# A change to a kernel

A Trainium2 kernel in raw Bass. Each change is traced through the code before it is run; then its result is given, and at the end why.

## The inputs

From the reference program:

~~~python
D_MODEL = 1024
BATCH = 1
SEQ = 256
DEPTH = 2
CHUNK = 64
Q_BLOCK = 128
D_FF = 2816
EPS = 1e-6
MLA_HEADS = 8
MLA_NOPE = 64
MLA_ROPE = 32
MLA_QK = MLA_NOPE + MLA_ROPE
MLA_V = 64
Q_LORA = 256
KV_LORA = 128
ROPE_BASE = 10000.0
RWKV_HEADS = 8
RWKV_HEAD = 64
RWKV_W = RWKV_HEADS * RWKV_HEAD
DECAY_LORA = 64
A_LORA = 64
GATE_LORA = 160
GN_EPS = 64e-5
MLA_W = MLA_HEADS * MLA_V
MIX_W = MLA_W + RWKV_W
MLA_IN = Q_LORA + KV_LORA + MLA_ROPE
RWKV_SIZES = (RWKV_W, DECAY_LORA, RWKV_W, RWKV_W, A_LORA, GATE_LORA)
RWKV_IN = sum(RWKV_SIZES)
N_IN = MLA_IN + RWKV_IN
kernel_name = 'hybrid_mla_rwkv7_macaron_encoder'
f32 = jnp.float32
_drawn_inputs = setup_inputs
def setup_inputs(seed: int = 0) -> dict:
    key = jax.random.key(seed)
    ks = jax.random.split(key, 40)
    cnt = [0]
    L = DEPTH
    def nxt():
        kk = ks[cnt[0]]
        cnt[0] += 1
        return kk
    def nrm(shape, scale):
        return jax.random.normal(nxt(), shape, jnp.float32) * scale
    def gain(shape):
        return 1.0 + nrm(shape, 0.05)
    def unif(shape, lo, hi):
        return jax.random.uniform(nxt(), shape, jnp.float32, lo, hi)
    return {
        'x': nrm((BATCH, SEQ, D_MODEL), 1.0),
        'ffn1_norm': gain((L, D_MODEL)),
        'ffn1_w_gate': nrm((L, D_MODEL, D_FF), D_MODEL ** -0.5),
        'ffn1_w_up': nrm((L, D_MODEL, D_FF), D_MODEL ** -0.5),
        'ffn1_w_down': nrm((L, D_FF, D_MODEL), D_FF ** -0.5),
        'mix_norm': gain((L, D_MODEL)),
        'w_in': nrm((L, D_MODEL, N_IN), D_MODEL ** -0.5),
        'q_lat_norm': gain((L, Q_LORA)),
        'w_q_up': nrm((L, Q_LORA, MLA_HEADS * MLA_QK), Q_LORA ** -0.5),
        'kv_lat_norm': gain((L, KV_LORA)),
        'w_kv_up': nrm((L, KV_LORA, MLA_HEADS * (MLA_NOPE + MLA_V)), KV_LORA ** -0.5),
        'q_norm': gain((L, MLA_QK)),
        'k_norm': gain((L, MLA_QK)),
        'shift_mu': unif((L, RWKV_IN), 0.0, 1.0),
        'w0': unif((L, RWKV_W), -4.0, 0.0),
        'w2': nrm((L, DECAY_LORA, RWKV_W), 0.5 * DECAY_LORA ** -0.5),
        'a0': nrm((L, RWKV_W), 0.1),
        'a2': nrm((L, A_LORA, RWKV_W), A_LORA ** -0.5),
        'g2': nrm((L, GATE_LORA, RWKV_W), GATE_LORA ** -0.5),
        'k_k': 0.85 + nrm((L, RWKV_W), 0.05),
        'k_a': gain((L, RWKV_W)),
        'r_k': nrm((L, RWKV_HEADS, RWKV_HEAD), 0.1),
        'gn_gain': gain((L, RWKV_W)),
        'gn_bias': nrm((L, RWKV_W), 0.02),
        'out_norm_mla': gain((L, MLA_W)),
        'out_norm_rwkv': gain((L, RWKV_W)),
        'w_out': nrm((L, MIX_W, D_MODEL), MIX_W ** -0.5),
        'ffn2_norm': gain((L, D_MODEL)),
        'ffn2_w_gate': nrm((L, D_MODEL, D_FF), D_MODEL ** -0.5),
        'ffn2_w_up': nrm((L, D_MODEL, D_FF), D_MODEL ** -0.5),
        'ffn2_w_down': nrm((L, D_FF, D_MODEL), D_FF ** -0.5),
    }
def setup_inputs(seed=0):
    import zlib
    import numpy as np
    out = dict(_drawn_inputs(seed))
    spreads = {}
    factors = {'k_k': 2.86, 'gn_bias': 3.239, 'ffn2_norm': 2.701}
    for name, (base, spread) in spreads.items():
        noise = np.random.default_rng([zlib.crc32(name.encode()), seed]).standard_normal(out[name].shape)
        drawn = base * np.exp(spread * noise) if base else spread * noise
        out[name] = __import__('jax').numpy.asarray(drawn.astype(out[name].dtype))
    for name, factor in factors.items():
        out[name] = (out[name] * factor).astype(out[name].dtype)
    return out
~~~

## The kernel

This version passes the check below. Parts that the changes do not touch are left out, as marked.

~~~python
from contextlib import ExitStack
import numpy as np
import concourse.bass as bass
from concourse import mybir
F32 = mybir.dt.float32
F32R = mybir.dt.float32r
BF16 = mybir.dt.bfloat16
I32 = mybir.dt.int32
ALU = mybir.AluOpType
ACT = mybir.ActivationFunctionType
AX_X = mybir.AxisListType.X
P = 128
SEQ, D, DEPTH, F = 256, 1024, 2, 2816
DT, FT = D // P, F // P
H, NOPE, ROPE, DV = 8, 64, 32, 64
QK = NOPE + ROPE
QL, KVL = 256, 128
RW, HEAD, C = 512, 64, 64
NC = SEQ // C
HP = RW // P
# ... lines 21 to 23 left out
O_WL = O_R + RW
O_K = O_WL + 64
O_V = O_K + RW
O_AL = O_V + RW
# ... lines 28 to 53 left out
for _name, _k in [("ident", 128), ("ones", 128), ("onesbd", 128), ("meanbd", 128), ("eyes", 64), ("upper", 128),
# ... lines 55 to 58 left out
def shape_constants():
# ... lines 60 to 68 left out
    put("onesbd", same)
# ... lines 70 to 87 left out
        self.sem, self.names, self.n = sem, names, 0
        assert len(set(names)) == len(names)
    def at(self, rnd, name):
        return rnd * len(self.names) + (self.names.index(name) + 1)
    def step(self, name):
        assert self.names[self.n % len(self.names)] == name, (name, self.names[self.n % len(self.names)])
        self.n += 1
        return 1
# ... lines 96 to 127 left out
LO, UP = slice(0, 64), slice(64, 128)
# ... lines 129 to 136 left out
def max_steps(p):
    return [f"mask{p}", f"max{p}", f"nmax{p}"]
def pair(name):
    return [f"{name}_{b}" for b in range(2)]
MIX_V = (["prm1", "prm", "omm", "half_wa", "one_k", "half_k", "qkcol"] + NORM_V
         + ["pr_q0", "pr_q1", "pr_kv"] + tile_steps("gp") + tile_steps("wa", "lat_ms", *newton("lat")) + tile_steps("k0")
         + tile_steps("k1", "lat_n") + tile_steps("k2", "kg", "kr_m", "kr", "lat_lo") + tile_steps("k3", "kv_e")
         + tile_steps("r0", "kkms", *newton("kk"), "kkw", "lc") + tile_steps("r1", "kk", "kk2", "a_c", "b_c") + tile_steps("r2")
         + tile_steps("r3") + tile_steps("v0", "p1a0", "p1a1", "p1_0", "p1_1") + tile_steps("v1")
         + tile_steps("v2", "kmod") + tile_steps("v3", "r_c") + ["pr_g0", "t0_0", "t0_1", "sh_g0"]
         + pair("um1") + ["kss", "qkms"] + newton("qk") + ["rqs", "k_c", "tc1_0"] + pair("br") + ["tc1_1"]
# ... lines 148 to 155 stand in the diff
MIX_A = (NORM_A + ["lat_sq", "mu_gp", "mu_wa", "tanh_w", "mu_k0", "mu_k1", "kpe", "kpsq", "mu_k2", "lat_hi", "tz", "ta",
                   "mu_k3", "lw", "kksq", "kv_e", "mu_r0", "ksq0", "qe0", "qe1", "E", "einv", "mu_r1", "ksq", "qsq0",
# ... lines 158 to 172 stand in the diff
def build(nc, x, par, w, consts, out):
    with ExitStack() as ctx:
        def sb(name, shape, dt=F32):
            return ctx.enter_context(nc.sbuf_tensor(name, shape, dt))
        def sem(name):
            return ctx.enter_context(nc.semaphore(name))
        bank = [ctx.enter_context(nc.psum_tensor(f"bank{i}", [P, 512], F32)) for i in range(8)]
        cst = sb("cst", [P, NCONST])
        rows1 = sb("rows1", [8, P])
        rows = sb("rows", [NROWS - 8, P])
        prm = sb("prm", [P, NROWS])
        omm = sb("omm", [P, MU_N])
        half = sb("half", [P, 17])
        qkgain = sb("qkgain", [P, 2, ROPE])
        qkcol = sb("qkcol", [P, 2])
        xtok = sb("xtok", [P, 2, D])
        xhi = sb("xhi", [P, DT, SEQ], F32R)
        xlo = sb("xlo", [P, DT, SEQ], F32R)
        raw = sb("raw", [P, RING, 1024])
        whi = sb("whi", [P, RING, 1024], F32R)
        wlo = sb("wlo", [P, RING, 1024], F32R)
        hhi = sb("hhi", [P, 2, SEQ], F32R)
        hlo = sb("hlo", [P, 2, SEQ], F32R)
        root = sb("root", [P, 3, 32])
        R = sb("R", [P, SEQ])
# ... lines 198 to 203 stand in the diff
        lora = sb("lora", [P, 3, SEQ])
        kpe = sb("kpe", [P, 2, ROPE])
        kpe_s = sb("kpe_s", [P, 256])
        work = sb("work", [P, 16, 1024])
        gram = sb("gram", [P, 2, 2, G, C])
        tokens = sb("tokens", [P, 3, G, C])
        solved = sb("solved", [P, G, C])
        soft = sb("soft", [P, 3072])
        vals = sb("vals", [P, 1024])
        def unit(i, n=1):
            return work[:, i:i + n, :].rearrange("p u n -> p (u n)")
        def stacks(i):
            return unit(i).rearrange("p (g i) -> p g i", g=G)
        def double(i):
            return unit(i, 2).rearrange("p (g s i) -> p g s i", g=G, s=2)
# ... lines 219 to 225 stand in the diff
        b_tok, k_tok, v_tok = (tokens[:, i] for i in range(3))
        tC, pC, uC = stacks(6), stacks(7), stacks(1)
        rec = unit(3).rearrange("p (s h i) -> p s h i", s=4, h=HP)
        yT, yN, ysc = unit(6), unit(5), unit(14)
        lat = unit(14)[:, 0:768].rearrange("p (t n) -> p t n", t=3)
        lat_sq = unit(15)[:, 0:768].rearrange("p (t n) -> p t n", t=3)
        qk = soft[:].rearrange("p (s g d) -> p s g d", s=2, g=2 * H)
        early = tokens[:].rearrange("p a g c -> p (a g c)")
        junk = early.rearrange("p (s g d) -> p s g d", s=2, g=2 * H)
        turning = [unit(3)[:, 256 * i:256 * (i + 1)].rearrange("p (t h d) -> p t h d", t=2, h=H) for i in range(4)]
        kpe_g, kpe_r, kpe_m = (kpe_s[:, 64 * i:64 * i + 64] for i in range(3))
        kpe_m2 = kpe_s[:, 192:256]
        qkT = [[unit(u).rearrange("p (h n) -> p h n", h=4) for u in us] for us in ((4, 5), (8, 0))]
        V = vals[:].rearrange("p (t h d) -> p t h d", t=2, h=H)
        prob = soft[:].rearrange("p (h k) -> p h k", h=H)
        probT = [unit(u)[:, 512 * i:512 * (i + 1)] for u in (4, 8, 0) for i in range(2)]
        ymla = unit(9).rearrange("p (t n) -> p t n", t=2)
        rqs = stat[:, 40:56]
        xlat = [sb(f"xlat{i}", [P, 3, SEQ], F32R) for i in range(2)]
        scrap2 = unit(1)
        xsq = unit(3, 2).rearrange("p (t n) -> p t n", t=2)
        ft = unit(5).rearrange("p (s n) -> p s n", n=SEQ)
        gs = unit(6)[:, 0:512].rearrange("p (s n) -> p s n", n=SEQ)
        def con(name):
            lo, hi = CONST[name]
            return cst[:, lo:hi]
        ident = con("ident")
# ... lines 253 to 257 left out
        raw_in = [sem(f"raw_in{i}") for i in range(RING)]
        hi_ready = sem("hi_ready")
        lo_ready = sem("lo_ready")
        w_used = sem("w_used")
        x_ready = sem("x_ready")
        tanh_done, hhi_done, hlo_done = sem("tanh_done"), sem("hhi_done"), sem("hlo_done")
        h_steps = sem("h_steps")
        once = sem("once")
        x_turned, out_done = sem("x_turned"), sem("out_done")
        ffn_dve, ffn_act, ffn_pe = Steps(sem("ffn_dve"), NORM_V), Steps(sem("ffn_act"),
                                                                        NORM_A), Steps(sem("ffn_pe"),
# ... lines 269 to 275 stand in the diff
            return phase * 4 + (i + 1)
        def mixed(l, name):
            return mix_block(l, name).number + (RING + 1)
        def x_quarter(i):
            return xtok[:, i % 2, 512 * (i // 2):512 * (i // 2 + 1)]
        def turn_bank(phase, t):
            b = ((5, 6, 7, 0), (4, 5, 6, 7), (0, 1, 2, 3))[phase % 3][t // 2]
            return bank[b][:, SEQ * (t % 2):SEQ * (t % 2 + 1)]
        def tile_done(l, which, kind, f):
            return ffn_block(l, which, kind, f).number + (RING + 1)
        block = ctx.enter_context(nc.Block())
        @block.gpsimd
        def _(pool):
            pool.memset(zeros[:], 0.0).then_inc(once, 1)
# ... lines 290 to 295 stand in the diff
        def _(sp):
            sp.dma_start(cst[:], consts).then_inc(const_in, 16)
            for i in range(4):
                tok, d = P * (i % 2), 512 * (i // 2)
                sp.dma_start(x_quarter(i), x[0, tok:tok + P, d:d + 512]).then_inc(x_in[i // 2], 16)
            def load(b, dst, src):
                sp.wait_ge(lo_ready, b.number + 1)
                sp.dma_start(dst, src).then_inc(raw_in[b.slot], 16)
            def columns(src, l, first, n=P):
                return src[bass.ds(l, 1), :, bass.ds(first, n)].rearrange("a (t p) n -> p (a t) n", p=P)
            def in_slot(b, n=P):
                return raw[:, b.slot, 0:DT * n].rearrange("p (t n) -> p t n", t=DT)
            def parameter_rows(l):
                sp.wait_ge(once, ONCE)
# ... lines 310 to 341 left out
            for l in range(DEPTH):
# ... lines 343 to 349 left out
                for name in MIX_BLOCKS:
# ... lines 351 to 355 left out
                    elif name == "gp":
# ... lines 357 to 361 left out
                        sp.dma_start(g2a, flat("g2", l, 0, P)).then_inc(small_in, 16)
                        sp.dma_start(g2b[64:96, :], flat("g2", l, P, GLORA)).then_inc(small_in, 16)
# ... lines 364 to 385 left out
        def _(act):
            def split(b, width=1024, halves=None):
# ... lines 388 to 391 left out
                nc.scalar.activation(whi[:, b.slot, 0:width], raw[:, b.slot, 0:width],
                                     ACT.Copy).then_inc(hi_ready, 1)
            def norm(st, phase, gain, between):
# ... lines 395 to 401 left out
                for i in range(4):
                    act.wait_ge(x_turned, turned(phase, i))
                    for t in (2 * i, 2 * i + 1):
                        ins = nc.scalar.activation(xhi[:, t, :], turn_bank(phase, t), ACT.Copy, scale=col(gain, t))
# ... lines 406 to 410 left out
            def ffn(l, which):
# ... lines 412 to 425 left out
                def down(f, parity):
# ... lines 427 to 434 left out
                    nc.scalar.activation(hhi[:, parity, :], ft[:, 2 + parity, :], ACT.Copy).then_inc(hhi_done, 1)
                ffn_order(act, gate, up, down)
            def mixing(l):
# ... lines 438 to 441 left out
                def mu(t):
                    i = RW_TILES.index(t) % 2
                    act.wait_ge(mix_dve.sem, mix_dve.at(l, f"pr_{t}"))
                    nc.scalar.activation(shift[:, i, 1:SEQ + 1], scaled[:, i, :], ACT.Copy,
# ... lines 446 to 472 left out
                nc.scalar.activation(lora[LO, 0, :], lora[LO, 0, :],
# ... lines 474 to 477 left out
                nc.scalar.activation(kpe[:].rearrange("p t n -> p (t n)"), bank[6][:, 0:2 * ROPE],
                                     ACT.Copy).then_inc(mix_act.sem, mix_act.step("kpe"))
# ... lines 480 to 486 left out
                nc.scalar.activation(xlat[0][:], lat, ACT.Copy).then_inc(mix_act.sem, mix_act.step("lat_hi"))
                for nm, b0, dst in (("z", 4, zl), ("a", 6, ta)):
# ... lines 489 to 497 left out
                nc.scalar.activation(zl, zl, ACT.Identity, bias=half[:, 16:17],
                                     scale=-DECAY / 2).then_inc(mix_act.sem, mix_act.step("lw"))
                act.wait_ge(mix_dve.sem, mix_dve.at(l, "sh_k3"))
                for j in range(4):
                    ins = nc.scalar.activation(sc[:, SEQ * j:SEQ * (j + 1)], kT[:, SEQ * j:SEQ * (j + 1)], ACT.Square,
# ... lines 503 to 506 left out
                for j in range(2):
# ... lines 508 to 510 left out
                    nc.scalar.activation(qk[:, 1, h0:h0 + 4, 0:NOPE], kv[:, :, 0:NOPE], ACT.Copy)
                    ins = nc.scalar.activation(V[:, t, 4 * hf:4 * hf + 4, :], kv[:, :, NOPE:], ACT.Copy)
# ... lines 513 to 516 left out
                for hf in range(2):
                    ahead(14 + hf)
                    act.wait_ge(w_used, mixed(l, f"qup{hf}"))
                    for t in range(2):
                        h0 = H * t + 4 * hf
                        ins = nc.scalar.activation(qk[:, 0, h0:h0 + 4, :],
                                                   bank[4 + 2 * t + hf][:, 0:384].rearrange("p (h d) -> p h d", h=4),
                                                   ACT.Copy)
                    ins.then_inc(mix_act.sem, mix_act.step(f"qe{hf}"))
                act.wait_ge(mix_dve.sem, mix_dve.at(l, "lc"))
                lc_g = lc.rearrange("p (g i) -> p g i", g=G)
                nc.scalar.activation(E[:, :, 1:C + 1], lc_g, ACT.Exp).then_inc(mix_act.sem, mix_act.step("E"))
                nc.scalar.activation(einv, lc, ACT.Exp, scale=-1.0).then_inc(mix_act.sem, mix_act.step("einv"))
# ... lines 530 to 537 left out
                act.wait_ge(mix_act.sem, mix_act.at(l, "ta"))
                for j in range(4):
                    ins = nc.scalar.activation(kf[:, SEQ * j:SEQ * (j + 1)], ta[:, SEQ * j:SEQ * (j + 1)], ACT.Identity,
# ... lines 541 to 543 left out
                for b in range(2):
                    act.wait_ge(mix_pe.sem, mix_pe.at(l, f"gb{b}"))
                    nc.scalar.activation(M1[:, 8 * b:8 * b + 8, 0, :], bank[4 + b][:].rearrange("p (g i) -> p g i", g=8),
                                         ACT.Copy).then_inc(mix_act.sem, mix_act.step(f"m1_{b}"))
# ... lines 548 to 553 left out
                nc.scalar.activation(lora[:, 1, :], lora[:, 1, :], ACT.Tanh, scale=0.5)
                nc.scalar.activation(lora[64:96, 2, :], lora[64:96, 2, :], ACT.Tanh,
                                     scale=0.5).then_inc(mix_act.sem, mix_act.step("gs0"))
                def kept_p(k):
                    for b in range(2):
                        act.wait_ge(mix_pe.sem, mix_pe.at(l, f"p{k}_{b}"))
                        dst = solved[:, 8 * b:8 * b + 8, :] if k == LEVELS else pC[:, 8 * b:8 * b + 8, :]
                        nc.scalar.activation(dst, bank[2 + b][:].rearrange("p (g i) -> p g i", g=8),
                                             ACT.Copy).then_inc(mix_act.sem, mix_act.step(f"pc{k}_{b}"))
                def kept_tokens(name, dst):
                    for b in range(2):
                        act.wait_ge(mix_pe.sem, mix_pe.at(l, f"{name}_{b}"))
                        nc.scalar.activation(dst[:, 8 * b:8 * b + 8, :], bank[6 + b][:].rearrange("p (g i) -> p g i", g=8),
                                             ACT.Copy).then_inc(mix_act.sem, mix_act.step(f"{name}_{b}"))
                def kept_qk(m):
                    hq, s = m // 2, m % 2
                    for t in range(2):
                        act.wait_ge(mix_pe.sem, mix_pe.at(l, f"Q{m}_{t}"))
                        nc.scalar.activation(qkT[s][hq][0:QK, :, P * t:P * (t + 1)],
                                             bank[6 + t][0:QK, :].rearrange("p (h n) -> p h n", h=4), ACT.Copy,
                                             scale=qkcol[0:QK, s:s + 1]).then_inc(mix_act.sem, mix_act.step(f"Q{m}_{t}"))
                act.wait_ge(mix_act.sem, mix_act.at(l, "qsq"))
                kept_tokens("tb", b_tok)
                kept_tokens("tv", v_tok)
                kept_p(1)
                kept_tokens("tk", k_tok)
                kept_p(2)
                kept_p(3)
                act.wait_ge(mix_dve.sem, mix_dve.at(l, "k_c"))
                kept_qk(0)
                kept_qk(1)
                kept_p(4)
                act.wait_ge(mix_dve.sem, mix_dve.at(l, "rk"))
# ... lines 587 to 596 stand in the diff
                kept_gate(0)
# ... lines 598 to 604 stand in the diff
                nc.scalar.activation(ysc, yT, ACT.Square).then_inc(mix_act.sem, mix_act.step("gsq"))
                kept_prob(3)
                kept_prob(4)
                kept_prob(5)
                for i in range(2):
                    act.wait_ge(mix_pe.sem, mix_pe.at(l, f"yT{i}"))
                    for f in (2 * i, 2 * i + 1):
                        nc.scalar.activation(xhi[:, f, :], bank[2 + f][:, 0:SEQ],
                                             ACT.Copy, scale=col("out_norm_mla", f)).then_inc(mix_act.sem, mix_act.step(f"yhi{f}"))
                    for t in range(2):
                        ins = nc.scalar.activation(scrap2[:, 512 * t + SEQ * i:512 * t + SEQ * (i + 1)],
                                                   ymla[:, t, SEQ * i:SEQ * (i + 1)], ACT.Square,
                                                   accum_out=stat[:, 160 + 2 * i + t:161 + 2 * i + t])
                    ins.then_inc(mix_act.sem, mix_act.step("ysq" if i else "ysq0"))
# ... lines 619 to 621 left out
                for j in range(HP):
                    nc.scalar.activation(xhi[:, 4 + j, :], yN[:, SEQ * j:SEQ * (j + 1)], ACT.Copy,
# ... lines 624 to 627 left out
            act.wait_ge(once, ONCE)
# ... lines 629 to 633 left out
        def _(dve):
# ... lines 635 to 675 left out
            def parameters(l):
# ... lines 677 to 687 left out
                V_.tensor_tensor(qkcol[:], prm[:, ROW["q_norm"]:ROW["q_norm"] + 2], con("tail").to_broadcast((P, 2)),
# ... lines 689 to 743 left out
            def mixing(l):
# ... lines 745 to 760 left out
                dve.wait_ge(once, ONCE)
                norm(mix_dve, mix_act, mix_pe, l, l * 3 + 1, "mix_norm", 7, between, before_row, ffn_residual(l, 0))
                dest = {"gp": lora[:, 2, :], "wa": lora[:, 0, :], "g0": lora[:, 1, :]}
                for j in range(4):
                    dest.update({f"r{j}": tiles(rT, j), f"k{j}": tiles(kT, j), f"v{j}": tiles(vT, j)})
# ... lines 766 to 778 left out
                def highest(p):
                    m0 = 64 + 4 * p
                    dve.wait_ge(mix_pe.sem, mix_pe.at(l, f"sc{p}"))
# ... lines 782 to 816 left out
                def table(name):
                    return con(name).rearrange("p (t d) -> p t d", t=2)
# ... lines 819 to 824 left out
                lo_half, hi_half = slice(0, ROPE // 2), slice(ROPE // 2, ROPE)
# ... lines 826 to 852 left out
                rsqrt(mix_dve, l, "kk", 16)
                V_.tensor_copy(sc.rearrange("p (g i) -> p g i", g=16),
                               root[:, 1, 0:16].unsqueeze(2).to_broadcast((P, 16, 64))).then_inc(mix_dve.sem, mix_dve.step("kkw"))
                dve.wait_ge(mix_act.sem, mix_act.at(l, "lw"))
                for j in range(4):
                    ins = V_.tensor_tensor_scan(tiles(lc, j), con("reset"), tiles(zl, j), 0.0, ALU.mult, ALU.add)
                ins.then_inc(mix_dve.sem, mix_dve.step("lc"))
# ... lines 860 to 862 left out
                for j in range(4):
                    ins = V_.scalar_tensor_tensor(tiles(kk, j), tiles(kT, j), col("k_k", j),
                                                  bank[4 + j // 2][:, SEQ * (j % 2):SEQ * (j % 2 + 1)], ALU.mult, ALU.mult)
                ins.then_inc(mix_dve.sem, mix_dve.step("kk"))
                dve.wait_ge(mix_dve.sem, mix_dve.at(l, "kk"))
                dve.wait_ge(mix_act.sem, mix_act.at(l, "einv"))
                V_.scalar_tensor_tensor(lc, ta, 1.0, kk, ALU.add, ALU.mult).then_inc(mix_dve.sem, mix_dve.step("kk2"))
# ... lines 870 to 874 left out
                per_chunk(lambda c: V_.scalar_tensor_tensor(grouped(AR[:, :, 0, :])[:, c], chunked(kk)[:, c],
# ... lines 876 to 878 left out
                per_chunk(lambda c: V_.scalar_tensor_tensor(grouped(bC)[:, c], chunked(lc)[:, c], 0.5,
                                                            chunked(einv)[:, c], ALU.mult,
# ... lines 881 to 884 left out
                for b in range(2):
                    dve.wait_ge(mix_act.sem, mix_act.at(l, f"m1_{b}"))
                    V_.tensor_tensor(eight(pC, b), bank8(4 + b), con("level1T").unsqueeze(1).to_broadcast((P, 8, C)),
                                     ALU.mult).then_inc(mix_dve.sem, mix_dve.step(f"p1a{b}"))
                for b in range(2):
                    dve.wait_ge(mix_dve.sem, mix_dve.at(l, f"p1a{b}"))
                    V_.tensor_tensor(eight(pC, b), eight(pC, b), con("eyes").unsqueeze(1).to_broadcast((P, 8, C)),
# ... lines 892 to 895 left out
                V_.tensor_tensor(kmod, kT, kf, ALU.mult).then_inc(mix_dve.sem, mix_dve.step("kmod"))
                scale("v3"), ahead(22), mixed_with_last("v3")
                per_chunk(lambda c: V_.tensor_tensor(grouped(AR[:, :, 1, :])[:, c], chunked(rT)[:, c],
# ... lines 899 to 905 left out
                upper = con("upper").rearrange("p (s i) -> p s i", s=2)
                def masked_u(k):
                    lev = con("level")[:, 64 * (k - 1):64 * k].unsqueeze(1).to_broadcast((P, 8, C))
# ... lines 909 to 935 left out
                dve.wait_ge(mix_dve.sem, mix_dve.at(l, "kmod"))
                per_chunk(lambda c: V_.tensor_tensor(grouped(kC)[:, c], chunked(kmod)[:, c],
                                                     chunked(einv)[:, c], ALU.mult)).then_inc(mix_dve.sem, mix_dve.step("k_c"))
# ... lines 939 to 964 left out
                for t in range(2):
                    x1, x2 = qk[:, 0, H * t:H * (t + 1), NOPE:NOPE + 16], qk[:, 0, H * t:H * (t + 1), NOPE + 16:QK]
                    cos, sin = (con(n)[:, 16 * t:16 * t + 16].unsqueeze(1).to_broadcast((P, H, 16)) for n in ("cos", "sin"))
                    for i, (a, b) in enumerate(((x1, cos), (x2, sin), (x2, cos), (x1, sin))):
# ... lines 969 to 972 left out
                x1, x2 = (qk[:, 0, :, o:o + 16] for o in (NOPE, NOPE + 16))
                m4 = [v.rearrange("p t h d -> p (t h) d") for v in turning]
                V_.tensor_tensor(x1, m4[0], m4[1], ALU.subtract)
                V_.tensor_tensor(x2, m4[2], m4[3], ALU.add).then_inc(mix_dve.sem, mix_dve.step("qr"))
                masked_u(4)
                dve.wait_ge(mix_dve.sem, mix_dve.at(l, "k_c"))
                for j in range(4):
                    ins = V_.scalar_tensor_tensor(tiles(kmod, j), tiles(rT, j), col("r_k", j), tiles(kmod, j), ALU.mult,
                                                  ALU.mult)
                ins.then_inc(mix_dve.sem, mix_dve.step("rk"))
                dve.wait_ge(mix_act.sem, mix_act.at(l, "gs0"))
                V_.tensor_scalar(lora[:, 1, :], lora[:, 1, :], 0.5, 0.5, ALU.mult,
                                 ALU.add).then_inc(mix_dve.sem, mix_dve.step("gs0"))
                V_.tensor_scalar(lora[64:96, 2, :], lora[64:96, 2, :], 0.5, 0.5, ALU.mult,
                                 ALU.add).then_inc(mix_dve.sem, mix_dve.step("gs1"))
                kept_t(4, 0), kept_t(4, 1)
                masked_u(5)
                def four(i):
                    return bank[i][:, 0:256].rearrange("p (h i) -> p h i", h=HP)
# ... lines 992 to 1006 stand in the diff
                        highest(c)
                    if c < NC - 1:
                        dve.wait_ge(mix_pe.sem, mix_pe.at(l, f"s{c}"))
                        grown = four(6)
                        new = rec[:, 2 + (c + 1) % 2]
                        if c:
                            V_.tensor_tensor(new, grown, rec[:, 2 + c % 2], ALU.add).then_inc(mix_dve.sem, mix_dve.step(f"sa{c}"))
                            dve.wait_ge(mix_dve.sem, mix_dve.at(l, f"sa{c}"))
                            grown = new
                        V_.tensor_tensor(new, grown, E_c[:, c, :, C:C + 1].to_broadcast((P, HP, HEAD)),
                                         ALU.mult).then_inc(mix_dve.sem, mix_dve.step(f"s{c}"))
# ... lines 1018 to 1025 left out
                dve.wait_ge(mix_pe.sem, mix_pe.at(l, "mean"))
                for b in range(2):
                    s = slice(512 * b, 512 * (b + 1))
                    ins = V_.tensor_tensor(yT[:, s], yT[:, s], bank[4 + b][:], ALU.subtract)
                ins.then_inc(mix_dve.sem, mix_dve.step("yc"))
                dve.wait_ge(mix_act.sem, mix_act.at(l, "ex3"))
# ... lines 1032 to 1034 left out
                def normalised(i):
                    dve.wait_ge(mix_pe.sem, mix_pe.at(l, f"pv{i}"))
                    for t in range(2):
                        s = slice(SEQ * i, SEQ * (i + 1))
# ... lines 1039 to 1044 left out
                dve.wait_ge(mix_pe.sem, mix_pe.at(l, "var"))
# ... lines 1046 to 1049 left out
                V_.tensor_copy(sc.rearrange("p (g i) -> p g i", g=16),
# ... lines 1051 to 1061 left out
                for b in range(2):
                    s = slice(512 * b, 512 * (b + 1))
                    ins = V_.tensor_tensor(yT[:, s], yT[:, s], bank[6 + b][:], ALU.mult)
                ins.then_inc(mix_dve.sem, mix_dve.step("gy"))
                dve.wait_ge(mix_dve.sem, mix_dve.at(l, "gy"))
                y_h = yT.rearrange("p (c h i) -> p h c i", c=NC, h=HP)
                for j in range(HP):
                    ins = V_.tensor_scalar(tiles(yN, j).rearrange("p (c i) -> p c i", c=NC), y_h[:, j],
                                           col("gn_gain", j), col("gn_bias", j), ALU.mult, ALU.add)
                ins.then_inc(mix_dve.sem, mix_dve.step("gg"))
                ahead(out0 + 3)
                dve.wait_ge(mix_dve.sem, mix_dve.at(l, "gg"))
# ... lines 1074 to 1080 stand in the diff
                    dve.wait_ge(mix_act.sem, mix_act.at(l, f"yhi{4 + j}"))
                    V_.scalar_tensor_tensor(xlo[:, 4 + j, :], tiles(yN, j), col("out_norm_rwkv", j),
                                            xhi[:, 4 + j, :].bitcast(F32), ALU.mult,
                                            ALU.subtract).then_inc(mix_dve.sem, mix_dve.step(f"ylo{4 + j}"))
                ahead(out0 + 5)
                dve.wait_ge(mix_act.sem, mix_act.at(l, "ysq"))
                V_.tensor_tensor(root[:, 2, 0:2], stat[:, 160:162], stat[:, 162:164],
                                 ALU.add).then_inc(mix_dve.sem, mix_dve.step("yss"))
                dve.wait_ge(mix_dve.sem, mix_dve.at(l, "yss"))
                V_.tensor_scalar(root[:, 0, 0:2], root[:, 2, 0:2], 1.0 / (H * DV), EPS, ALU.mult,
                                 ALU.add).then_inc(mix_dve.sem, mix_dve.step("yms"))
# ... lines 1092 to 1099 left out
                V_.tensor_scalar(root[:, 0, 0:2], bank[0][:, 0:2], 1.0 / RW, EPS, ALU.mult,
# ... lines 1101 to 1115 left out
        def _(pe):
            mm = nc.tensor.matmul
            def three(out, hi, lo, mhi, mlo, start, stop, **kw):
                mm(out, hi, mhi, start=start, stop=False, **kw)
                mm(out, hi, mlo, start=False, stop=False, **kw)
                return mm(out, lo, mhi, start=False, stop=stop, **kw)
# ... lines 1122 to 1124 left out
            def both(out, lhs, rhs, start, stop, **kw):
                for half in (LO, UP):
                    ins = mm(out[half], lhs[half], rhs[half], start=start, stop=stop, **kw)
# ... lines 1128 to 1139 left out
            def spread_rows(out, i):
                return mm(out, root[:, 1, i:i + 1].to_broadcast((P, P)), ident, start=True, stop=True)
            def spread_heads(b0):
                for j in range(8):
                    ins = mm(bank[b0 + j // 4][:, P * (j % 4):P * (j % 4 + 1)], sc[:, P * j:P * (j + 1)], ident,
# ... lines 1145 to 1151 left out
            def keep_clock(b, n):
                for _ in range(n):
                    mm(bank[b][:], zeros[:, 0:P], zeros[:], start=True, stop=True)
            def split_ready(b):
                pe.wait_ge(lo_ready, b.number + (RING + 1))
            def column_tile(b, out, wait=None, midway=None):
                for t in range(DT):
# ... lines 1159 to 1162 left out
                    s = slice(P * t, P * (t + 1))
# ... lines 1164 to 1166 left out
            def ffn(l, which):
# ... lines 1168 to 1187 left out
                def down(f, parity):
# ... lines 1189 to 1198 left out
                    for q in range(4):
                        n, s = slice(P * (q % 2), P * (q % 2 + 1)), slice(512 * (q // 2), 512 * (q // 2 + 1))
# ... lines 1201 to 1206 left out
            def mixing(l):
# ... lines 1208 to 1211 left out
                def tile(t):
# ... lines 1213 to 1215 left out
                    for kt in range(DT):
                        if i == 0 and kt % 2 == 0:
                            pe.wait_ge(mix_dve.sem, mix_dve.at(l, f"lo{kt // 2}"))
                        s = slice(P * kt, P * (kt + 1))
# ... lines 1220 to 1222 left out
                def scores(p):
                    pe.wait_ge(mix_act.sem, mix_act.at(l, f"ex{p - 1}" if p else "pc5_1"))
                    for j in range(2):
                        h = 2 * p + j
                        q, k = (qkT[s][h // 4][0:QK, h % 4] for s in range(2))
                        mm(bank[2][:, P * j:P * (j + 1)], q[:, 0:P], k[:, 0:P], start=True, stop=True)
                        ins = mm(bank[3][:, SEQ * j:SEQ * (j + 1)], q[:, P:SEQ], k, start=True, stop=True)
                    ins.then_inc(mix_pe.sem, mix_pe.step(f"sc{p}"))
# ... lines 1231 to 1236 left out
                one = con("ones")[:, 0:1]
                for t in range(2):
                    n = slice(P * t, P * (t + 1))
                    mm(bank[7][:, t:t + 1], lat_sq[:, 0, n], one, start=True, stop=False)
                    mm(bank[7][:, t:t + 1], lat_sq[:, 1, n], one, start=False, stop=True)
                    ins = mm(bank[7][:, 2 + t:3 + t], lat_sq[:, 2, n], one, start=True, stop=True)
# ... lines 1243 to 1249 left out
                for t in range(2):
                    ins = nc.tensor.transpose(bank[6][:, ROPE * t:ROPE * (t + 1)],
                                              lora[96:128, 2, P * t:P * (t + 1)], ident[96:128, 96:128])
# ... lines 1253 to 1258 left out
                for j in range(4):
                    half_bank, n = slice(SEQ * (j % 2), SEQ * (j % 2 + 1)), slice(P * j, P * (j + 1))
                    z = mm(bank[4 + j // 2][:, half_bank], w2a2[LO, n], lora[LO, 0, :], start=True, stop=True)
                    if j == 3:
                        z.then_inc(mix_pe.sem, mix_pe.step("z"))
                    a = mm(bank[6 + j // 2][:, half_bank], w2a2[UP, n], lora[UP, 0, :], start=True, stop=True)
# ... lines 1265 to 1268 left out
                pe.wait_ge(mix_act.sem, mix_act.at(l, "ta"))
                lat_hi, lat_lo = xlat
                for t in range(2):
                    n = slice(P * t, P * (t + 1))
                    for hf in range(2):
                        s = slice(512 * hf, 512 * (hf + 1))
# ... lines 1275 to 1280 left out
                heads = con("onesbd")[:, 0:P:64]
                for j in range(8):
                    ins = mm(bank[7][:, 2 * j:2 * j + 2], sc[:, P * j:P * (j + 1)], heads, start=True, stop=True)
                ins.then_inc(mix_pe.sem, mix_pe.step("kkss"))
                for hf in range(2):
# ... lines 1286 to 1288 left out
                    for t in range(2):
                        n = slice(P * t, P * (t + 1))
                        for kt in range(2):
                            s = slice(384 * kt, 384 * (kt + 1))
# ... lines 1293 to 1307 left out
                for b in range(2):
                    pe.wait_ge(mix_dve.sem, mix_dve.at(l, f"p1_{b}"))
                    pe.wait_ge(mix_dve.sem, mix_dve.at(l, f"pr_v{1 + b}"))
                    ins = mm(bank[2 + b][:], ident, pC[:, 8 * b:8 * b + 8, :].rearrange("p g i -> p (g i)"),
# ... lines 1312 to 1314 left out
                eyes = con("eyes")
# ... lines 1316 to 1321 left out
                vT_g = vT.rearrange("p (h c i) -> p c h i", h=HP, c=NC)
# ... lines 1323 to 1357 left out
                for k in LV:
# ... lines 1359 to 1369 left out
                    for b in range(2):
                        if b < len(FILLS[k]):
                            fill(FILLS[k][b])
                        pe.wait_ge(mix_dve.sem, mix_dve.at(l, f"um{k}_{b}"))
                        if k > 1:
                            pe.wait_ge(mix_act.sem, mix_act.at(l, f"pc{k - 1}_{b}"))
                        if not last:
                            for j in range(8):
                                g = 8 * b + j
                                ins = both(bank[b][:, 64 * j:64 * (j + 1)], pC[:, g, :], uC[:, g, :], False,
                                           k == LEVELS - 1, skip_group_check=True)
                            ins.then_inc(mix_pe.sem, mix_pe.step(f"t{k}_{b}"))
                        for j in range(8):
                            g = 8 * b + j
# ... lines 1384 to 1405 stand in the diff
                    y_b = bank[c // 2]
                    for h in range(HP):
                        s = slice(64 * h, 64 * (h + 1))
                        ins = both(bank[4][:, s], M2[:, 4 * c + h, 0, :], v_tok[:, 4 * c + h, :], h == 0, c == 0,
                                   skip_group_check=True)
                    if c:
                        pe.wait_ge(mix_dve.sem, mix_dve.at(l, f"s{c - 1}"))
                        for h in range(HP):
                            ins = both(bank[4][:, 64 * h:64 * (h + 1)], AR[:, 4 * c + h, 0, :], rec[:, 2 + c % 2, h, :],
                                       False, True, skip_group_check=True)
# ... lines 1416 to 1428 stand in the diff
                        for h in range(HP):
                            g, o = 4 * c + h, bank[6][:, 64 * h:64 * (h + 1)]
                            both(o, k_tok[:, g, :], v_tok[:, g, :], True, False)
                            ins = both(o, b_tok[:, g, :], rec[:, 1, h, :], False, True)
                        ins.then_inc(mix_pe.sem, mix_pe.step(f"s{c}"))
                    if c == 2:
                        pe.wait_ge(mix_dve.sem, mix_dve.at(l, "bonus1"))
                    for h in range(HP):
                        g, o = 4 * c + h, y_b[:, 256 * (c % 2) + 64 * h:256 * (c % 2) + 64 * (h + 1)]
                        both(o, v_tok[:, g, :], M2[:, g, 1, :], True, False)
                        ins = both(o, rec[:, 1, h, :], M1[:, g, 1, :], False, c == 0)
# ... lines 1440 to 1453 stand in the diff
                    if i == 0:
                        pe.wait_ge(mix_act.sem, mix_act.at(l, "ex1"))
                    for j in range(4):
                        ins = turn(bank[6 + i % 2][:, P * j:P * (j + 1)], prob[:, 4 * b + j, P * m:P * (m + 1)])
                    ins.then_inc(mix_pe.sem, mix_pe.step(f"pT{i}"))
                def attended(h):
                    b, j = h // 4, h % 4
                    if j == 0:
                        st = mix_act if b else mix_dve
                        pe.wait_ge(st.sem, st.at(l, f"pT{3 * b + 2}"))
                        if b:
                            pe.wait_ge(st.sem, st.at(l, "pT4"))
                        else:
                            pe.wait_ge(mix_act.sem, mix_act.at(l, "pT0"))
                    s, n = slice(DV * h, DV * (h + 1)), slice(P * j, P * (j + 1))
                    mm(bank[6 * b][:, s], probT[3 * b][:, n], V[:, 0, h, :], start=True, stop=True)
                    mm(bank[6 * b + 1][:, s], probT[3 * b + 1][:, n], V[:, 0, h, :], start=True, stop=False)
                    ins = mm(bank[6 * b + 1][:, s], probT[3 * b + 2][:, n], V[:, 1, h, :], start=False, stop=True)
# ... lines 1472 to 1482 left out
                for b in range(2):
                    ins = mm(bank[4 + b][:], con("meanbd"), yT[:, 512 * b:512 * (b + 1)], start=True, stop=True)
                ins.then_inc(mix_pe.sem, mix_pe.step("mean"))
                for h in range(4):
                    attended(h)
                pe.wait_ge(mix_act.sem, mix_act.at(l, "ex3"))
# ... lines 1489 to 1491 left out
                pe.wait_ge(mix_act.sem, mix_act.at(l, "gsq"))
                for j in range(8):
                    ins = mm(bank[4][:, 2 * j:2 * j + 2], ysc[:, P * j:P * (j + 1)], con("meanbd")[:, 0:P:64],
                             start=True, stop=True)
                ins.then_inc(mix_pe.sem, mix_pe.step("var"))
# ... lines 1497 to 1500 left out
                def output(k):
                    b = blk(f"out{k}")
                    pe.wait_ge(mix_dve.sem, mix_dve.at(l, f"ylo{max(k, 1)}"))
                    for q in range(4):
                        n, s = slice(P * (q % 2), P * (q % 2 + 1)), slice(512 * (q // 2), 512 * (q // 2 + 1))
# ... lines 1506 to 1522 left out
                for t in range(2):
                    for j in range(4):
                        ins = mm(bank[0][:, t:t + 1], ysc[:, SEQ * j + P * t:SEQ * j + P * (t + 1)], one,
# ... lines 1526 to 1533 left out
            pe.wait_ge(once, 1)
# ... lines 1535 to 1561 left out
~~~

## The check

Each version is built for the chip and then run in the instruction-level simulator with its race detector on. The run must end, and the outputs must be finite and agree with the reference within bounds. A version can fail by a data race, a semaphore race, a deadlock, NaN or inf, wrong values, a read of memory that it has not written, or a refusal by the build. The simulator fills memory that was never written with NaN and refuses most reads of bytes that still belong to an earlier tile. The race detector takes semaphore waits and drains, with what follows from them, as order. Queue order serves between TensorE's matmuls and transposes, except in the row-tile case below; on another engine it does not order a compute instruction's write after an earlier compute instruction's read, whatever the distance. It also counts as data races, when nothing orders them, two engines on one PSUM bank and 32-partition quadrant, reads included; two matmuls from different row tiles of one tiling mode into one bank and quadrant; and two Pool instructions in which different Q7 cores both read or both write the same 16 partitions, the cores being counted from each operand's start partition. A wait on an engine's compute instruction covers its earlier compute instructions. Most reads of SBUF or PSUM bytes last written under another tensor's name are refused, padding included.

## Change 1, to the kernel above

~~~diff
--- before.py
+++ after.py
@@ -148,8 +148,8 @@
          + pair("um2") + ["kn", "kx", "tc2_0"] + pair("gk") + ["tc2_1", "qg"]
          + pair("um3") + pair("gl") + ["qr_m"] + pair("tc3") + ["qr"]
          + pair("um4") + ["rk", "gs0", "gs1"] + pair("tc4") + pair("um5")
-         + ["x0", "u0", "s0"] + max_steps(0) + ["x1", "u1", "sa1", "s1"] + max_steps(1)
-         + ["ye0", "x2", "bonus0", "bonus1", "u2"] + max_steps(2) + ["sa2", "s2", "x3", "u3"] + max_steps(3)
+         + ["x0", "u0", "s0"] + max_steps(0) + ["x1", "bonus0", "u1", "sa1", "s1"] + max_steps(1)
+         + ["ye0", "x2", "bonus1", "u2"] + max_steps(2) + ["sa2", "s2", "x3", "u3"] + max_steps(3)
          + ["ye1", "pT1", "pT2", "yc", "rinv", "o0", "gv"] + newton("gv") + ["gvw", "ylo0", "ylo1", "o1", "ylo2", "ylo3", "gy", "gg", "gb", "gm"]
          + [f"ylo{4 + j}" for j in range(HP)] + ["yss", "yms"] + newton("ym")
          + [f"resm{i}" for i in range(4)] + ["rms"] + newton("rms"))
@@ -158,15 +158,15 @@
                    "mu_r2", "mu_r3", "kf", "mu_v0", "m1_0", "m1_1", "qsq", "mu_v1", "mu_v2", "mu_v3", "mu_g0", "gs0"]
          + pair("tb") + pair("tv") + pair("pc1") + pair("tk") + pair("pc2") + pair("pc3")
          + pair("Q0") + pair("Q1") + pair("pc4") + pair("Q2") + pair("Q3") + pair("pc5")
-         + ["gT0", "ex0", "gT1", "ex1", "ex2", "pT0", "ex3", "gsq", "pT3", "pT4", "pT5", "yhi0", "yhi1", "ysq0", "yhi2", "yhi3", "ysq"]
+         + ["gT0", "ex0", "gT1", "ex1", "gT2", "ex2", "gT3", "pT0", "ex3", "gsq", "pT3", "pT4", "pT5", "yhi0", "yhi1", "ysq0", "yhi2", "yhi3", "ysq"]
          + [f"yhi{4 + j}" for j in range(HP)] + ["rsq"])
 MIX_P = (["prm1", "prm", "rb", "latss", "latb", "peT", "z", "a", "kkss", "kkb", "gb0", "gb1", "tp0", "tp1", "ti0", "ti1"]
          + [x for k in LV for x in [f"u{k}_0", f"u{k}_1"]
             + (pair("tb") if k == 1 else [])
             + [y for b in range(2) for y in (pair(FILLS[k][b]) if b < len(FILLS[k]) else [])
                + ([f"t{k}_{b}"] if k < LEVELS else []) + [f"p{k}_{b}"]]]
-         + ["x0", "sc0", "u0", "gup_0", "s0", "y0", "gup_1", "x1", "sc1", "u1", "s1", "y1", "bsum_0", "bsum_1", "x2", "u2", "sc2",
-            "s2", "y2", "x3", "u3", "sc3", "y3", "pT0", "pT1", "pT2", "mean", "pv0", "pT3", "pT4", "pT5", "var",
+         + ["x0", "sc0", "u0", "gup_0", "s0", "y0", "bsum_0", "x1", "sc1", "u1", "gup_1", "s1", "y1", "bsum_1",
+            "x2", "gup_2", "u2", "sc2", "s2", "y2", "x3", "gup_3", "u3", "sc3", "y3", "pT0", "pT1", "pT2", "mean", "pv0", "pT3", "pT4", "pT5", "var",
             "yT0", "pv1", "yT1", "gvb", "rms", "sum0", "sum1", "sum2"])
 def mu_col(tile):
     return {"wa": ("mu_wa", 0), "g0": ("mu_g", 0), "gp": ("mu_g2", 0)}.get(tile) or (f"mu_{tile[0]}", int(tile[1]))
@@ -198,6 +198,7 @@
         scaled = sb("scaled", [P, 2, SEQ])
         ymr = sb("ymr", [P, 2])
         zeros = sb("zeros", [P, 512], BF16)
+        g2b = sb("g2b", [96, RW])
         E = sb("E", [P, G, C + 1])
         stat = sb("stat", [P, 256])
         shift = sb("shift", [P, 2, SEQ + 1])
@@ -219,7 +220,7 @@
         rT, kT, vT, zl, ta, lc, kk, sc, einv, kmod, gT, bonus = (unit(i) for i in range(12))
         w2a2 = unit(10)[:, 0:RW]
         kf = unit(10)
-        g2a, g2b = unit(11)[:, 0:RW], unit(11)[:, RW:2 * RW]
+        g2a = unit(11)[:, 0:RW]
         AR = double(12)
         bC, kC = stacks(14), stacks(15)
         M1, M2 = (gram[:, i].rearrange("p s g i -> p g s i") for i in range(2))
@@ -269,7 +270,7 @@
                                                                                        ["rb", "sum0", "sum1", "sum2"])
         mix_dve, mix_act, mix_pe = Steps(sem("mix_dve"), MIX_V), Steps(sem("mix_act"),
                                                                        MIX_A), Steps(sem("mix_pe"), MIX_P)
-        ONCE = 6
+        ONCE = 7
         def quarter(phase, i):
             return (phase - 1) * 4 + (i + 1)
         def turned(phase, i):
@@ -290,6 +291,7 @@
             pool.memset(shift[:], 0.0).then_inc(once, 1)
             pool.memset(E[:, :, 0:1], 1.0).then_inc(once, 1)
             pool.memset(stat[:], 0.0).then_inc(once, 1)
+            pool.memset(g2b[0:64, :], 0.0).then_inc(once, 1)
             pool.memset(rows[:], 0.0).then_inc(once, 1)
             pool.memset(half[:, 16:17], -DECAY / 2).then_inc(once, 1)
         @block.sync
@@ -587,10 +589,10 @@
                 kept_qk(2)
                 kept_qk(3)
                 kept_p(5)
-                def kept_gate(j):
-                    act.wait_ge(mix_pe.sem, mix_pe.at(l, f"gup_{j}"))
-                    nc.scalar.activation(gT[:, 512 * j:512 * (j + 1)], bank[7][:],
-                                         ACT.Copy).then_inc(mix_act.sem, mix_act.step(f"gT{j}"))
+                def kept_gate(i):
+                    act.wait_ge(mix_pe.sem, mix_pe.at(l, f"gup_{i}"))
+                    nc.scalar.activation(gT[:, SEQ * i:SEQ * (i + 1)], bank[7][:, SEQ * (i % 2):SEQ * (i % 2 + 1)],
+                                         ACT.Copy).then_inc(mix_act.sem, mix_act.step(f"gT{i}"))
                 def kept_prob(i):
                     act.wait_ge(mix_pe.sem, mix_pe.at(l, f"pT{i}"))
                     nc.scalar.activation(probT[i], bank[6 + i % 2][:], ACT.Copy).then_inc(mix_act.sem, mix_act.step(f"pT{i}"))
@@ -598,7 +600,9 @@
                 exps(0)
                 kept_gate(1)
                 exps(1)
+                kept_gate(2)
                 exps(2)
+                kept_gate(3)
                 kept_prob(0)
                 exps(3)
                 act.wait_ge(mix_dve.sem, mix_dve.at(l, "yc"))
@@ -992,15 +996,15 @@
                 def bonus_half(b):
                     dve.wait_ge(mix_pe.sem, mix_pe.at(l, f"bsum_{b}"))
                     s = slice(512 * b, 512 * (b + 1))
-                    V_.tensor_tensor(bonus[:, s], bank[1 if b else 7][:], vT[:, s], ALU.mult).then_inc(mix_dve.sem, mix_dve.step(f"bonus{b}"))
+                    V_.tensor_tensor(bonus[:, s], bank[1][:], vT[:, s], ALU.mult).then_inc(mix_dve.sem, mix_dve.step(f"bonus{b}"))
                 def kept_y(b):
                     dve.wait_ge(mix_pe.sem, mix_pe.at(l, f"y{2 * b + 1}"))
                     V_.tensor_copy(yT[:, 512 * b:512 * (b + 1)], bank[b][:]).then_inc(mix_dve.sem, mix_dve.step(f"ye{b}"))
                 for c in range(NC):
                     dve.wait_ge(mix_pe.sem, mix_pe.at(l, f"x{c}"))
                     V_.tensor_copy(rec[:, 0], four(4)).then_inc(mix_dve.sem, mix_dve.step(f"x{c}"))
-                    if c == 2:
-                        bonus_half(0), bonus_half(1)
+                    if c in (1, 2):
+                        bonus_half(c - 1)
                     dve.wait_ge(mix_pe.sem, mix_pe.at(l, f"u{c}"))
                     V_.tensor_copy(rec[:, 1], four(5)).then_inc(mix_dve.sem, mix_dve.step(f"u{c}"))
                     if c > 1:
@@ -1074,7 +1078,7 @@
                 dve.wait_ge(mix_dve.sem, mix_dve.at(l, "bonus1"))
                 V_.tensor_tensor(yN, yN, bonus, ALU.add).then_inc(mix_dve.sem, mix_dve.step("gb"))
                 dve.wait_ge(mix_dve.sem, mix_dve.at(l, "gb"))
-                dve.wait_ge(mix_act.sem, mix_act.at(l, "gT1"))
+                dve.wait_ge(mix_act.sem, mix_act.at(l, "gT3"))
                 V_.tensor_tensor(yN, yN, gT, ALU.mult).then_inc(mix_dve.sem, mix_dve.step("gm"))
                 ahead(out0 + 4)
                 for j in range(HP):
@@ -1384,22 +1388,19 @@
                             ins = both(bank[2 + b][:, 64 * j:64 * (j + 1)], uC[:, g, :], pC[:, g, :], False, last,
                                        skip_group_check=True)
                         ins.then_inc(mix_pe.sem, mix_pe.step(f"p{k}_{b}"))
-                def gate_half(j):
-                    if j:
-                        pe.wait_ge(mix_act.sem, mix_act.at(l, "gT0"))
+                def gate_tile(i):
+                    if i:
+                        pe.wait_ge(mix_act.sem, mix_act.at(l, f"gT{i - 1}"))
                     else:
                         pe.wait_ge(mix_act.sem, mix_act.at(l, "Q3_1"))
                         pe.wait_ge(mix_dve.sem, mix_dve.at(l, "gs1"))
-                    for i in (2 * j, 2 * j + 1):
-                        o = bank[7][:, SEQ * (i % 2):SEQ * (i % 2 + 1)]
-                        mm(o, g2a[:, P * i:P * (i + 1)], lora[:, 1, :], start=True, stop=False)
-                        ins = mm(o, g2b[64:96, P * i:P * (i + 1)], lora[64:96, 2, :], start=False, stop=True)
-                    ins.then_inc(mix_pe.sem, mix_pe.step(f"gup_{j}"))
+                    o, n = bank[7][:, SEQ * (i % 2):SEQ * (i % 2 + 1)], slice(P * i, P * (i + 1))
+                    mm(o, g2a[:, n], lora[:, 1, :], start=True, stop=False)
+                    mm(o, g2b[:, n], lora[0:96, 2, :], start=False, stop=True).then_inc(mix_pe.sem,
+                                                                                       mix_pe.step(f"gup_{i}"))
                 def bonus_sum(b):
-                    if b == 0:
-                        pe.wait_ge(mix_act.sem, mix_act.at(l, "gT1"))
-                        pe.wait_ge(mix_dve.sem, mix_dve.at(l, "rk"))
-                    mm(bank[1 if b else 7][:], con("onesbd"), kmod[:, 512 * b:512 * (b + 1)], start=True,
+                    pe.wait_ge(mix_dve.sem, mix_dve.at(l, "bonus0" if b else "rk"))
+                    mm(bank[1][:], con("onesbd"), kmod[:, 512 * b:512 * (b + 1)], start=True,
                        stop=True).then_inc(mix_pe.sem, mix_pe.step(f"bsum_{b}"))
                 pe.wait_ge(mix_dve.sem, mix_dve.at(l, "gl_1"))
                 for c in range(NC):
@@ -1416,13 +1417,15 @@
                     ins.then_inc(mix_pe.sem, mix_pe.step(f"x{c}"))
                     if c < 2:
                         scores(c)
+                    else:
+                        gate_tile(c)
                     pe.wait_ge(mix_dve.sem, mix_dve.at(l, f"x{c}"))
                     for h in range(HP):
                         ins = both(bank[5][:, 64 * h:64 * (h + 1)], solved[:, 4 * c + h, :], rec[:, 0, h, :], True, True)
                     ins.then_inc(mix_pe.sem, mix_pe.step(f"u{c}"))
-                    if c == 0:
-                        gate_half(0)
-                    if c > 1:
+                    if c < 2:
+                        gate_tile(c)
+                    else:
                         scores(c)
                     pe.wait_ge(mix_dve.sem, mix_dve.at(l, f"u{c}"))
                     if c < NC - 1:
@@ -1440,14 +1443,12 @@
                         if c:
                             ins = both(o, rec[:, 2 + c % 2, h, :], AR[:, g, 1, :], False, True)
                     ins.then_inc(mix_pe.sem, mix_pe.step(f"y{c}"))
-                    if c == 0:
-                        gate_half(1)
-                    if c == 1:
-                        bonus_sum(0), bonus_sum(1)
+                    if c < 2:
+                        bonus_sum(c)
                 def turned_prob(i):
                     b, m = i // 3, i % 3
                     if i == 1:
-                        pe.wait_ge(mix_dve.sem, mix_dve.at(l, "bonus0"))
+                        pe.wait_ge(mix_act.sem, mix_act.at(l, "gT3"))
                     if i > 1:
                         st = mix_dve if i in (3, 4) else mix_act
                         pe.wait_ge(st.sem, st.at(l, f"pT{i - 2}"))
~~~

### Trace

1. Hunks in order.
- MIX_V: `bonus0` moves to between `x1` and `u1`; `bonus1` stays after `x2`.
- MIX_A: `gT0..gT3` replace `gT0`, `gT1`. MIX_P: `gup_0..gup_3`, with `bsum_0` after `y0` and `bsum_1` after `y1`.
- New SBUF tensor `g2b` of [96, 512] F32; only `g2a` is still in `unit(11)[:, 0:RW]`.
- `ONCE` goes from 6 to 7, with a Pool memset of `g2b[0:64, :]`.
- ACT: `kept_gate(i)` evacuates 256 columns of bank 7 into a quarter of `gT`.
- DVE: `bonus_half` always reads bank 1, at c = 1 and c = 2. `gm` waits `gT3`.
- PE: `gate_tile(i)` replaces `gate_half(j)`; `bonus_sum` always writes bank 1; both move in the chunk loop; `turned_prob(1)` waits `gT3`.

2. Step order on PE. By the code: c = 0 gives x0, sc0, u0, gup_0, s0, y0, bsum_0. c = 1 gives x1, sc1, u1, gup_1, s1, y1, bsum_1. c = 2 gives x2, gup_2, u2, sc2, s2, y2. c = 3 gives x3, gup_3, u3, sc3, y3. The new MIX_P list is the same, so the `step` assertion holds. MIX_V for c = 1 is x1, bonus0, u1, sa1, s1; the code copies x1, calls `bonus_half(0)`, then waits for u1. That agrees as well. ACT runs gT0, ex0, gT1, ex1, gT2, ex2, gT3, pT0, ex3, as listed.

3. Is there a cycle? `gate_tile(1)` waits gT0, which needs only gup_0. `gate_tile(2)` waits gT1, which ACT reaches after ex0; `gate_tile(3)` waits gT2, after ex1. `scores(2)` waits ex1 and `scores(3)` waits ex2, both behind gT quarters that PE has already produced. `bonus_sum(1)` waits bonus0, which needs bsum_0 from the trip before. No printed wait points forward.

4. The `once` count. Pool memsets are zeros, shift, E, stat, g2b, rows, half: seven increments against `ONCE = 7`. DVE does `dve.wait_ge(once, ONCE)` at the start of mixing, and `gate_tile(0)` waits for DVE's `gs1`, so the zero rows 0:64 are in place before PE reads `g2b`. Rows 64:96 come from the printed DMA; the PE wait on it is in a left-out part.

5. The new operands `g2b[:, n]` and `lora[0:96, 2, :]` both start at partition 0 with K = 96, the extent that the `scores` operands use too, so they are legal. Rows 0:64 of `lora[:, 2, :]` meet zero weights. They belong to the gp destination `lora[:, 2, :]`; the lines that fill it are left out, so their finiteness is not decided by the page. The 2 KiB per partition is small and the space total cannot be formed.

6. Bank 7. `gate_tile(0)` follows `Q3_1`, the last ACT read of that bank. Each later tile waits for the previous `gT`, so PE never writes it while ACT reads it. `turned_prob(1)` writes bank 7 after gT3. Closed by `pe.wait_ge(mix_act.sem, mix_act.at(l, f"gT{i - 1}"))`.

7. Bank 1. `bonus_sum(0)` waits `rk`; `bonus_sum(1)` overwrites after bonus0 has been read; y2 enters `bank[c // 2]` = bank 1 only after the `bonus1` wait at `c == 2`. Ordered among these.

8. SBUF aliasing of the bonus. In `rT, kT, vT, zl, ta, lc, kk, sc, einv, kmod, gT, bonus = (unit(i) for i in range(12))`, `bonus` is unit 11. `g2a = unit(11)[:, 0:RW]` is columns 0 to 511 of the same unit. `bonus_half(0)` writes `bonus[:, 0:512]`: every byte of `g2a`. Does any gate tile still read `g2a` after or beside this write?

9. In the old code `bonus_sum(0)` waited `gT1`, and gT1 follows gup_1, which covers all four tiles. So the overwrite came after the last `g2a` read. The change removes that wait; `bonus_sum(0)` now waits only `rk`.

10. Trip c = 0: `gate_tile(0)` reads `g2a[:, 0:128]` and precedes bsum_0 on PE. `bonus_half(0)` waits bsum_0, and a wait on an engine's compute instruction covers its earlier compute instructions, so that pair is ordered.

11. Trip c = 1. DVE: wait PE `x1`, copy rec 0, increment `x1`, wait `bsum_0` (already passed), write unit 11 columns 0:512, then wait `u1`. PE: after x1 and sc1, wait DVE `x1`, issue the u1 matmuls, wait `gT0`, then read `g2a[:, 128:256]`. PE's DVE wait is for `x1`, which is before bonus0. ACT's gT0 needs gup_0 only. DVE's waits before the write end at PE `x1`, which is before gup_1. Thus the DVE write and the PE read of `g2a[:, 128:256]` have no path either way. The engines run independently unless a semaphore joins them, as the Trainium skill's architecture page says. This is a data race on SBUF.

12. Later trips. After y1, `bonus_sum(1)` waits DVE `bonus0`, so `gate_tile(2)` and `gate_tile(3)`, later on PE, are ordered after the overwrite. They read `g2a[:, 256:384]` and `[:, 384:512]` holding bonus products instead of gate weights. `gT` quarters 2 and 3 are wrong on every schedule, finite, and `gm` multiplies them into `yN`.

13. Can `g2a` have been reloaded or moved? The only printed load is `sp.dma_start(g2a, flat("g2", l, 0, P))`, in the gp branch before the tiles. The diff moved `g2b` alone out of unit 11.

14. Ranking. The unordered pair of step 11 occurs in the first layer at c = 1 and is visible to the race detector on any schedule. The wrong weights of step 12 follow from c = 2 and would be seen only when outputs are compared. The forecast is a data race between DVE's `bonus0` and PE's `gup_1` on unit 11, with wrong values behind it.

Verdict before the run: it fails with a data race (chance of passing: 3 in 100).

### Result

The version failed with a data race.

~~~text
RaceCondition: Single-core race (core 0)
READ(work) without proper synchronization with prior op WRITE(work) which is DVE instruction #427, but this READ is only synchronized with DVE instructions through #426.
Prior Instruction I-2368 : DVE TensorTensor wait:S[mix_pe]>=71 out=[dt.float32@work_set+11264:[[16384, 128], [1, 512]]] in=[dt.float32@bank1_set:[[512, 128], [1, 512]], dt.float32@work_set+2048:[[16384, 128], [1, 512]]] op=AluOpType.mult  update:S[mix_dve]++1
Current Instruction I-5504 :  PE Matmult wait:S[mix_act]>=67 out=[dt.float32@bank7_set+256:[[512, 128], [1, 256]]] in=[dt.float32@lora_set+256:[[768, 128], [1, 256]], dt.float32@work_set+11392:[[16384, 128], [1, 128]]] start_tensor_calc=True stop_tensor_calc=False tile_size=(128, 128) tile_position=(0, 0) 
~~~

## Trying a fix

Steps 8 to 12 found it: DVE instruction #427 is `bonus0` writing `work` columns 11264 on, and the PE read at 11392 is `g2a[:, 128:256]`. A repair must keep `g2a` through `gup_3`; `vT`, bonus's own input, is free to hold the product without new space.

~~~diff
--- before.py
+++ after.py
@@ -218,5 +218,6 @@
         def double(i):
             return unit(i, 2).rearrange("p (g s i) -> p g s i", g=G, s=2)
-        rT, kT, vT, zl, ta, lc, kk, sc, einv, kmod, gT, bonus = (unit(i) for i in range(12))
+        rT, kT, vT, zl, ta, lc, kk, sc, einv, kmod, gT = (unit(i) for i in range(11))
+        bonus = vT
         w2a2 = unit(10)[:, 0:RW]
         kf = unit(10)
~~~

The product now overwrites unit 2 in place, half by half, so no bonus write touches `g2a`. The `bsum_0` wait covers PE's earlier `vT` transposes, and `gb` still waits `bonus1`. No count or space changes. Risks: a left-out later use of `vT` or unit 2, and a fault that the race hid, likeliest unwritten rows 0:64 of `lora[:, 2, :]`. Neither shows in the printed lines, so passing is expected. Chance of passing: 83 in 100.

The patched version passed the check.

The pass confirms that the race is gone, on the simulator; the patched version was not run on a chip. The patch cures the fault: `bonus` no longer shares bytes with `g2a`, and no wait was added. All of the change's reordering stays; what is given up is `vT` after the bonus. That nothing later reads `vT` rested on left-out lines, as the forecast says, and the check bears it out.

## Why change 1 failed

The rule comes from the message and the architecture page: accesses of two engines to the same SBUF bytes, at least one of them a write, need an order between them through semaphores. Before the change, both calls of `gate_half` stood before `bonus_sum(0)` on PE, so DVE's wait for `bsum_0` covered every read of `g2a`. The `gT1` wait in `bonus_sum(0)` guarded bank 7 and was only a second path to the same order. The change puts `gate_tile(1)` to `gate_tile(3)` behind `bonus_sum(0)`, so the wait for `bsum_0` no longer covers their reads. A chip would be harmed too: its engines are joined by semaphores alone, and the overwritten weights of step 12 need no unlucky timing (not run).

The trace in hindsight. The forecast was right, by the true cause; steps 8, 10 and 11 decided it, and they hold. Step 9 states true facts but points to the removed wait; the old order did not depend on that wait, and what broke it is the move of the gate tiles behind `bsum_0`. Step 12's second fault, overwritten weights for tiles 2 and 3, follows from the code; the patched version does not have it, since `bonus` left unit 11. Steps 4 and 5 left open the wait on the `g2b` load and the contents of `lora` rows 0 to 63; the patched version keeps both operands and passes, which settles them for the simulator. Step 14's first layer is borne out: the DVE instruction waits `S[mix_pe]>=71`, and in the second layer the names of `MIX_P` that are printed outright already put `bsum_0` at 81 or more.

To carry over. When a change removes a wait or reorders an engine's instructions, list every buffer that shares bytes with its operands, and check that the next writer of those bytes is still ordered after the last reader. A wait on an engine's compute instruction covers the reads of the compute instructions queued before that instruction, and it loses those that are moved behind it.
